# A change to a kernel

A Trainium2 kernel in raw Bass. Each change is traced through the code before it is run; then its result is given, and at the end why.

## The inputs

From the reference program:

~~~python
D_MODEL = 1024
BATCH = 1
SEQ = 256
DEPTH = 2
GRID_W = 64
CTX_LEN = 256
HEAD_DIM = 64
ROPE_BASE = 10000.0
NORM_EPS = 1e-6
NEG_INF = -1e30
Q_BLOCK = 128
DIFF_HEADS = 4
DIFF_WIDTH = DIFF_HEADS * 2 * HEAD_DIM
NA_HEADS = 8
NA_WIDTH = NA_HEADS * HEAD_DIM
NA_MAX_ROWS = 8
NA_COLS = 16
AB_Q_COLS = DIFF_WIDTH + NA_WIDTH
AB_IN = 3 * DIFF_WIDTH + 3 * NA_WIDTH
AB_OUT = DIFF_WIDTH + NA_WIDTH
GQA_HEADS = 16
GQA_KV_HEADS = 4
GQA_GROUP = GQA_HEADS // GQA_KV_HEADS
SWA_WINDOW = 128
C_Q_COLS = GQA_HEADS * HEAD_DIM
C_KV_COLS = GQA_KV_HEADS * HEAD_DIM
C_IN = C_Q_COLS + 2 * C_KV_COLS
FFN_HIDDEN = (8 * D_MODEL + 3 * 256 - 1) // (3 * 256) * 256
N_EVEN = (DEPTH + 1) // 2
N_ODD = DEPTH // 2
DEPTH_2 = 4
N_MIXERS = 3
MEM_LEN = 256
BLOCK = 128
ROPE_THETA = 10000.0
NEG = -1e30
LN_EPS = 1e-5
RMS_EPS = 1e-6
A_HEADS = 16
A_KV_HEADS = 4
A_HEAD_DIM = 64
A_WINDOW = 128
LRU_WIDTH = D_MODEL
LRU_BLOCKS = 4
LRU_BLOCK_W = LRU_WIDTH // LRU_BLOCKS
LRU_CONV = 4
LRU_C = 8.0
def setup_inputs(seed=0):
    out = dict(first_inputs(seed))
    for name, value in second_inputs(seed + 1).items():
        if name != "x":
            out[name + "_2"] = value
    return out
def setup_inputs(seed=0):
    import zlib
    import numpy as np
    out = dict(_drawn_inputs(seed))
    spreads = {}
    factors = {'norm_g': 8.0,
     'diff_lambda': 8.0,
     'diff_sub_g': 8.0,
     'na_rpb': 8.0,
     'attn_sinks': 8.0,
     'final_g': 5.481,
     'a_sinks_2': 7.629,
     'b_conv_b_2': 8.0,
     'b_b_rgate_2': 38.513,
     'b_b_igate_2': 8.0,
     'c_q_norm_2': 8.0,
     'c_kv_norm_2': 8.0,
     'f_conv_b_2': 8.0}
    for name, (base, spread) in spreads.items():
        noise = np.random.default_rng([zlib.crc32(name.encode()), seed]).standard_normal(out[name].shape)
        drawn = base * np.exp(spread * noise) if base else spread * noise
        out[name] = jnp.asarray(drawn.astype(out[name].dtype))
    for name, factor in factors.items():
        out[name] = (out[name] * factor).astype(out[name].dtype)
    return out
~~~

## The kernel

This version passes the check below. Parts that the changes do not touch are left out, as marked.

~~~python
import math
from contextlib import ExitStack
import numpy as np
import concourse.bass as bass
from concourse import mybir
P = 128
T = 256
D = 1024
KD = D // P
UNIT = 1024
UC = UNIT // KD
RING = 4
# ... lines 13 to 43 left out
    at, n = {}, 0
    for name, size in sizes:
        at[name] = n
# ... lines 47 to 88 left out
    at, n = {}, 0
    for name, size in stages:
        at[name] = n
# ... lines 92 to 95 left out
class Ledger:
    def __init__(self):
        self.at = {}
# ... lines 99 to 102 left out
    def mark(self, semaphore, *event):
        name = self.name_of[id(semaphore)]
        self.count[name] += 1
        self.at[event] = (name, self.count[name])
        return semaphore, 1
    def when(self, *event):
        if event not in self.at:
            if self.final:
                raise KeyError(event)
            return next(iter(self.semaphores.values())), 1
        name, value = self.at[event]
        return self.semaphores[name], value
def write_program(nc, ins, out, ledger):
# ... lines 116 to 120 left out
    mark, when = ledger.mark, ledger.when
    with ExitStack() as ctx:
        def sb(name, cols, dt=fp32):
            return ctx.enter_context(nc.sbuf_tensor(name, [P, cols], dt))
        xt = sb("xt", 8 * 2 * T)
        high = sb("high", 8 * 2 * T, fp32r)
        low = sb("low", 8 * 2 * T, fp32r)
        qt = sb("qt", 8 * 2 * T)
# ... lines 129 to 146 left out
        soft = sb("soft", 112)
        neg_sinks = sb("neg_sinks", 48)
        ones = sb("ones", P)
        mean_of = sb("mean_of", P)
# ... lines 151 to 156 stand in the diff
            semaphores[name] = ctx.enter_context(nc.semaphore(name))
            return semaphores[name]
        loaded = [sem(f"unit_loaded_{s}") for s in range(RING)]
        unit_high = sem("unit_high")
# ... lines 161 to 167 left out
        proj_ready = sem("proj_ready")
        stats_ready = sem("stats_ready")
# ... lines 170 to 177 left out
        dve_done = sem("dve_done")
# ... lines 179 to 187 left out
        ledger.begin(semaphores)
        def X(k, s, n=T):
            return xt[:, 2 * T * k + T * s:2 * T * k + T * s + n]
# ... lines 191 to 196 left out
        def Q2(k):
            return qt[:, 2 * T * k:2 * T * (k + 1)]
        def K2(k):
            return kt[:, 2 * T * k:2 * T * (k + 1)]
        def Q1(k):
            return qt[:, T * k:T * (k + 1)]
# ... lines 203 to 208 left out
        def const(name, n, at=0):
            return consts[:, CONSTS[name] + at:CONSTS[name] + at + n]
        def sq(k):
            return scr[:, T * k:T * (k + 1)]
        def sq2(k):
# ... lines 214 to 222 left out
        def whole(buffer, u):
# ... lines 224 to 381 left out
        with nc.Block() as block:
            @block.sync
            def _(sp):
                sp.dma_start(cols[:, :], ins["cols"]).then_inc(columns_loaded, 16)
                stream = ins["units"]
                for u in range(RING):
                    sp.dma_start(whole(ring, u), stream[u]).then_inc(loaded[u], 16)
# ... lines 389 to 394 left out
                for u in range(rounds * RING, N_UNITS):
                    sp.wait_ge(unit_ready, u + 1 - RING)
                    sp.dma_start(whole(ring, u), stream[u]).then_inc(loaded[u % RING], 16)
                for k in range(KD):
                    sp.wait_ge(*when("final", "x", k))
                    sp.dma_start(out[k], X(k, 0)).then_inc(stored, 16)
                sp.wait_ge(stored, 16 * KD)
            @block.tensor
            def _(pe):
                reader = {}
                state = {"owed": 0}
                def claim(b):
                    if b in reader:
                        pe.wait_ge(*when(*reader.pop(b)))
# ... lines 409 to 476 left out
                def ada_products(l, g, u, part=range(4)):
                    if 0 in part:
                        claim(7)
                    for e in part:
# ... lines 481 to 489 left out
                    if 3 in part:
                        mm.then_inc(*mark(proj_ready, "ada", l, g))
                        reader[7] = ("ada_rows", l, g)
                def ada_turn(l, g):
# ... lines 494 to 498 left out
                    reader[7] = ("ada_colsread", l, g)
                def rotate(st, m, src):
                    b = 4 + m % 2
                    claim(b)
                    pe.wait_ge(*when(st, "out", m))
                    pe.matmul(banks[b][:, 0:T], const("swap", P), src, start=True, stop=True
                              ).then_inc(*mark(rot_ready, st, "rot", m))
                    reader[b] = (st, "rotread", m)
                def stats(st, src, tiles=KD, mean=False, part=None):
                    weights = (mean_of if mean else ones)[:, :]
                    for k in (range(tiles) if part is None else part):
                        if k == 0:
                            claim(7)
                        if mean:
                            pe.wait_ge(*when(st, "z", k))
                            pe.matmul(banks[7][:, 0:T], weights, src(k), start=(k == 0),
                                      stop=(k == tiles - 1), skip_group_check=True)
                        pe.wait_ge(*when(st, "sq", k))
                        mm = pe.matmul(banks[7][:, T:2 * T], weights, sq(k), start=(k == 0 and not mean),
                                       stop=(k == tiles - 1), skip_group_check=True)
                    if k == tiles - 1:
                        mm.then_inc(*mark(stats_ready, st, "stats"))
                        reader[7] = (st, "statsread")
                def stats_both(st, part=range(KD)):
                    for k in part:
                        if k == 0:
                            claim(7)
                        pe.wait_ge(*when(st, "sq", k))
                        mm = pe.matmul(banks[7][:, :], ones[:, :], sq2(k), start=(k == 0), stop=(k == KD - 1))
# ... lines 528 to 542 stand in the diff
                    last = len(items) - 1
                    turn = turn_plan(items, SUB_TURNS if st == "at0" else [])
                    def turn_bank(*key):
                        claim(turn[key])
# ... lines 547 to 554 left out
                    def scores(s, a):
                        if s > last:
# ... lines 557 to 564 left out
                        for i in range(2):
                            b, at = score_bank(s, a, i, shallow)
                            if shallow or i == 0:
                                claim(b)
                            parts = list(zip(h["q"][i], h["k"][i]))
                            for n, (q, k) in enumerate(parts):
                                mm = pe.matmul(banks[b][:, at:at + d["nk"][i]], q, k, start=(n == 0),
                                               stop=(n == len(parts) - 1))
                            if shallow or i == 1:
                                mm.then_inc(*mark(scores_ready, st, "scores", s, a, i))
                            reader[b] = (st, "exp", s, a, i)
                    def transposes(s, a):
                        d = items[s]
                        for n, (aa, blocks) in enumerate(fulls(d)):
# ... lines 579 to 586 left out
                            reader[b] = (st, "ptout", s, n)
                    def values(s):
# ... lines 589 to 591 left out
                        claim(b)
# ... lines 593 to 645 left out
                def ffn(name, src, ready):
# ... lines 647 to 650 left out
                    def gate_up(r, t, halves=(0, 1)):
                        if t >= 2:
                            pe.wait_ge(hid_ready, r * BODY + (base + t - 1))
                        for half in halves:
                            u = u0 + 3 * t + half - 1
                            pe.wait_ge(unit_ready, r * (3 * BODY) + (u + 1))
                            for k in range(KD):
                                one, mm = product(banks[4 + t % 2][:, T * half:T * (half + 1)], unit(u, k * P, P),
                                                  src(k), k == 0, k == KD - 1)
# ... lines 660 to 662 left out
                    def down(r, t, first=False, last=False):
                        u = u0 + 3 * t + (3 if last else 4)
                        if last:
# ... lines 666 to 668 left out
                        for mo in range(KD):
                            one, mm = product(banks[mo // 2][:, T * (mo % 2):T * (mo % 2) + T], unit(u, P * mo, P),
                                              hid_split(t), first and mo % 2 == 0, last, skip_group_check=True)
                            if mo == 0:
                                one.then_inc(unit_used, 1)
                            if last and mo % 2 == 1:
                                mm.then_inc(*mark(y_ready, name, "y", mo // 2))
                                reader[mo // 2] = (name, "zpair", mo // 2)
                    for k in range(KD):
                        pe.wait_ge(*when(*ready(k)))
                        for m in range(3):
                            if k == 0:
                                wait_unit(u0 + m)
                            one, mm = product(banks[4 + m // 2][:, T * (m % 2):T * (m % 2) + T], unit(u0 + m, k * P, P),
                                              src(k), k == 0 and m != 1, k == KD - 1, skip_group_check=True)
# ... lines 684 to 688 left out
                    for b in range(4):
                        claim(b)
# ... lines 691 to 695 left out
                    down(0, FT - 1, last=True)
                    state["owed"] = 1
                pe.wait_ge(*when("cond4"))
                pe.wait_ge(*when("ones"))
                for g in range(4):
# ... lines 701 to 704 left out
                    if g == 1:
                        stats_both("n0")
                project("ab", UNITS["ab"], 16, split(0, 2 * T), 2 * T, ready=lambda k: ("n01", "h", k))
                project_v("ab", UNITS["ab"] + 16, 4, tokens(0, 2 * T), 4)
                for m in ROT0:
                    rotate("ab", m, (Q2 if m < 8 else K2)(m % 8)[:, 0:T])
                ab_needs = [("ab", "rope", m) for m in ROT0] + [("ab", "out", 15), ("ab", "vout", 15)]
# ... lines 712 to 718 stand in the diff
                project("c_k", UNITS["c_in"], 2, split(0, 2 * T), 2 * T, ready=lambda k: ("n11", "h", k))
                for m in range(2):
                    rotate("c_k", m, K2(m)[:, 0:T])
                project_v("c_v", UNITS["c_in"] + 2, 1, tokens(0, 2 * T), 4)
                project("c_q", UNITS["c_in"] + 4, 8, split(0), T)
                for m in range(8):
                    rotate("c_q", m, Q1(m))
                c_needs = ([("c_q", "rope", m) for m in range(8)]
# ... lines 727 to 733 stand in the diff
                project_v("mem", UNITS["mem"] + 8, 4, tokens(0), 2)
                for l in range(LAYERS2):
                    xin = lambda k: X(k, 0)
                    xready = (lambda k: ("last1", "x", k)) if l == 0 else (lambda k, l=l: (f"ln{l - 1}2", "x", k))
# ... lines 738 to 752 left out
                    elif kind == 1:
# ... lines 754 to 756 left out
                        for n in range(16):
# ... lines 758 to 762 left out
                            claim(b)
# ... lines 764 to 773 left out
                            reader[b] = (st, "gateout", n)
                        project(st + "g2", UNITS[st + "_gate2"], 6, split(0), T)
                        attended = lambda k, st=st: (st + "y", "y", k)
                    else:
# ... lines 778 to 780 left out
                        stats(st + "cq", None, tiles=3)
                        stats(st + "ckv", None, tiles=2)
# ... lines 783 to 789 left out
                        for n in range(4):
                            t, u = n % 2, UNITS[st + "_ukv"] + 2 + n // 2
                            wait_unit(u)
                            claim(n)
# ... lines 794 to 799 left out
                            mm.then_inc(*mark(proj_ready, st, "v", n))
                            reader[n] = (st, "vout", n)
                        needs = ([(st + "uq", "rope", 8 + m) for m in range(4)]
                                 + [(st + "d", "rope", 5), (st + "uq", "out", 7), (st + "uk", "out", 7), (st, "vout", 3)])
# ... lines 804 to 816 stand in the diff
            def _(act):
                act.dma_start(consts[:, :], ins["consts"]).then_inc(consts_loaded, 16)
                act.dma_start(xt[:, :], ins["x"]).then_inc(x_loaded, 16)
                fed = [0]
                def feed(u):
                    while fed[0] < min(u + RING, N_UNITS):
# ... lines 823 to 826 left out
                        act.activation(whole(ring_high, v), whole(ring, v), ACT.Copy).then_inc(unit_high, 1)
# ... lines 828 to 835 left out
                def high_of(st, event, src, s=0, tiles=KD, at=0):
                    for k in range(tiles):
                        act.wait_ge(*when(st, event, k))
                        act.activation(hi(at + k, s), src(k), ACT.Copy).then_inc(*mark(act_done, st, "high", k))
# ... lines 840 to 855 left out
                def squares(st, src, tiles=KD, u0=None):
                    for k in range(tiles):
# ... lines 858 to 860 left out
                        act.activation(sq(k), src(k), ACT.Square).then_inc(*mark(act_done, st, "sq", k))
# ... lines 862 to 864 left out
                def squares_both(st, u0=None):
                    for k in range(KD):
# ... lines 867 to 870 left out
                        act.activation(sq2(k), X2(k), ACT.Square).then_inc(*mark(act_done, st, "sq", k))
# ... lines 872 to 889 left out
                def attention(st, items, ada=None):
                    shallow = ada is not None
                    ahead = 1 if shallow else 2
                    last = len(items) - 1
# ... lines 894 to 978 left out
                def ffn(name, aside=None):
# ... lines 980 to 982 left out
                    def tile(r, n):
                        b = banks[4 + n % 2]
                        def feed_tile(units):
                            for e in units:
# ... lines 987 to 989 left out
                                act.activation(whole(ring_high, u), whole(ring, u), ACT.Copy).then_inc(unit_high, 1)
# ... lines 991 to 1067 left out
                for l in range(LAYERS2):
# ... lines 1069 to 1074 left out
                    elif kind == 1:
# ... lines 1076 to 1096 left out
                        for m in range(8):
                            r_t = qt[:, T * m:T * (m + 1)]
# ... lines 1099 to 1102 left out
                        act.activation(qt[:, 2048:4096], qt[:, 2048:4096], ACT.Sqrt).then_inc(*mark(act_done, st, "mult"))
                        gelu(st + "g2", range(2, 8), u2)
                        high_of(st + "y", "value", lambda m: K1(m))
                    else:
# ... lines 1107 to 1109 left out
                        for name, m0, tiles in (("cq", 0, 3), ("ckv", 3, 2)):
                            if m0:
                                act.wait_ge(*when(st + "cq", "stats"))
                            for k in range(tiles):
                                act.wait_ge(*when(st + "d", "out", m0 + k))
                                act.activation(sq(k), spare(m0 + k), ACT.Square
                                               ).then_inc(*mark(act_done, st + name, "sq", k))
# ... lines 1117 to 1122 left out
                    for i in range(2):
                        squares(f"ln{l}{i}", lambda k: X(k, 0), u0=UNITS[st + "_out" if i == 0 else f"x{l}_out"])
                        root(f"ln{l}{i}")
                        affine(f"ln{l}{i}", 3 * l + i)
# ... lines 1127 to 1130 left out
                    squares(f"ln{l}2", lambda k: X(k, 0))
                    root(f"ln{l}2")
                    affine(f"ln{l}2", 3 * l + 2)
            @block.vector
            def _(dve):
# ... lines 1136 to 1140 left out
                def evacuate_v(st, tiles, dst):
                    for n in range(tiles):
                        dve.wait_ge(*when(st, "v", n))
                        d = dst(n)
                        dve.tensor_copy(d, banks[n % 4][:, 0:d.shape[1]]).then_inc(*mark(dve_done, st, "vout", n))
                def rope(st, m, x, kind):
                    b = 4 + m % 2
                    dve.wait_ge(*when(st, "rot", m))
                    s = scr[:, 4096 + T * (m % 4):4096 + T * (m % 4) + T]
                    dve.tensor_tensor(s, banks[b][:, 0:T], const("sin" + kind, T), ALU.mult
# ... lines 1151 to 1156 stand in the diff
                    dve.wait_ge(*when(st, "stats"))
                    b = banks[7]
                    if mean:
                        link(dve.tensor_copy(mu[:, :], b[:, 0:T]))
                        link(dve.tensor_tensor(var[:, T:2 * T], mu[:, :], mu[:, :], ALU.mult))
                        dve.tensor_tensor(var[:, 0:T], b[:, T:2 * T], var[:, T:2 * T], ALU.subtract
                                          ).then_inc(*mark(dve_done, st, "statsread"))
                        dve.wait_ge(*when(st, "statsread"))
                        dve.tensor_scalar(var[:, 0:T], var[:, 0:T], 0.0, eps, ALU.max, ALU.add
                                          ).then_inc(*mark(dve_done, st, "var"))
                        for k in range(2):
                            centre(st, k)
                    else:
                        dve.tensor_scalar(var[:, 0:T], b[:, T:2 * T], 1.0 / dim, eps, ALU.mult, ALU.add
                                          ).then_inc(*mark(dve_done, st, "var"))
                        ledger.at[(st, "statsread")] = ledger.at[(st, "var")]
                    dve.wait_ge(*when(st, "root"))
                    link(dve.reciprocal(rstd[:, 0:T], rstd[:, 0:T]))
                def norm_both(st):
                    dve.wait_ge(*when(st, "stats"))
                    dve.tensor_scalar(var[:, :], banks[7][:, :], 1.0 / D, EPS_RMS, ALU.mult, ALU.add
                                      ).then_inc(*mark(dve_done, st, "var"))
                    ledger.at[(st, "statsread")] = ledger.at[(st, "var")]
# ... lines 1180 to 1182 left out
                def scaled(st, l, which, s, part, at=0, tiles=range(KD)):
                    first, end = tiles[0], tiles[-1] + 1
                    for k in range(first, end + 2):
                        if k < end:
                            dve.scalar_tensor_tensor(out=tmp(k), in0=X(k, s), scalar=gain(l, which, s, k),
                                                     in1=rstd[:, at:at + T], op0=ALU.mult, op1=ALU.mult
                                                     ).then_inc(*mark(dve_done, st, "t", k))
                        if k >= first + 2:
                            j = k - 2
                            dve.wait_ge(*when(st, "high", j))
                            dve.scalar_tensor_tensor(out=lo(j, s), in0=tmp(j), scalar=mod(l, part, j, s),
                                                     in1=hi(j, s).bitcast(fp32), op0=ALU.add, op1=ALU.subtract
                                                     ).then_inc(*mark(dve_done, st, "h", j))
                def scaled_both(st, l, which, part):
                    for i in range(2 * KD + 2):
                        k, s = i // 2, i % 2
                        if k < KD:
                            dve.scalar_tensor_tensor(out=tmp(k, s), in0=X(k, s), scalar=gain(l, which, s, k),
                                                     in1=rstd[:, T * s:T * (s + 1)], op0=ALU.mult, op1=ALU.mult
                                                     ).then_inc(*mark(dve_done, f"{st}{s}", "t", k))
                        if i >= 2:
                            j = k - 1
                            dve.wait_ge(*when(f"{st}{s}", "high", j))
                            dve.scalar_tensor_tensor(out=lo(j, s), in0=tmp(j, s), scalar=mod(l, part, j, s),
                                                     in1=hi(j, s).bitcast(fp32), op0=ALU.add, op1=ALU.subtract
                                                     ).then_inc(*mark(dve_done, f"{st}{s}", "h", j))
                def low_of(st, event, src, s=0, tiles=KD, at=0, part=None):
                    for k in part or range(tiles):
                        dve.wait_ge(*when(st, "high", k))
                        dve.tensor_tensor(lo(at + k, s), src(k), hi(at + k, s).bitcast(fp32), ALU.subtract
                                          ).then_inc(*mark(dve_done, st, event, k))
                def centred(st):
                    for k in range(KD + 2):
                        if k < KD:
                            dve.wait_ge(*when(st, "c", k))
                            dve.tensor_tensor(tmp(k), tmp(k), rstd[:, 0:T], ALU.mult
                                              ).then_inc(*mark(dve_done, st, "t", k))
                        if k + 2 < KD:
                            centre(st, k + 2)
                        if k >= 2:
                            j = k - 2
# ... lines 1224 to 1235 stand in the diff
                        dve.scalar_tensor_tensor(out=X(k, s), in0=banks[k // 2][:, T * (k % 2):T * (k % 2 + 1)],
                                                 scalar=mod(l, 5, k, s), in1=X(k, s), op0=ALU.mult, op1=ALU.add
                                                 ).then_inc(*mark(dve_done, st, "z", k))
                        ledger.at[(name, "zpair", k // 2)] = ledger.at[(st, "z", k)]
                def residual(st, src):
                    for k in range(KD):
                        dve.wait_ge(*when(src, "proj", k))
# ... lines 1243 to 1248 stand in the diff
                        dve.scalar_tensor_tensor(out=X(k, 0), in0=X(k, 0), scalar=ALPHA,
                                                 in1=banks[k // 2][:, T * (k % 2):T * (k % 2 + 1)],
                                                 op0=ALU.mult, op1=ALU.add).then_inc(*mark(dve_done, st, "z", k))
                        ledger.at[(name, "zpair", k // 2)] = ledger.at[(st, "z", k)]
                def attention(st, items, ada=None):
                    shallow = ada is not None
                    ahead = 1 if shallow else 2
                    last = len(items) - 1
                    turn = turn_plan(items, SUB_TURNS if st == "at0" else [])
                    def lowest(s, a):
                        if s > last:
# ... lines 1260 to 1270 left out
                        for i in range(2):
# ... lines 1272 to 1274 left out
                            if width[i] < d["nk"][i]:
                                m = dve.tensor_reduce(one(NR if partly else NB, s, a, i),
                                                      banks[b][:, at + width[i]:at + d["nk"][i]], AX.X, ALU.min)
                        if partly:
                            link(m)
                        if h["masks"] is not None:
                            for i in range(2):
                                b, at = score_bank(s, a, i, shallow)
                                x = banks[b][:, at:at + width[i]]
                                m = dve.tensor_tensor_reduce(x, x, h["masks"][i], 1.0,
                                                             one(NR, s, a, i) if partly else floor,
                                                             ALU.add, ALU.min, one(NB, s, a, i))
                        m.then_inc(*mark(dve_done, st, "nb", s, a))
                    def out_pt(s, a):
                        d = items[s]
                        for n, (aa, blocks) in enumerate(fulls(d)):
                            if aa == a and not on_scalar(d, n):
                                dve.wait_ge(*when(st, "pt", s, n))
                                dve.tensor_copy(probs_t(n, 0, P * len(blocks)),
                                                banks[turn[s, n]][:, 0:P * len(blocks)]
                                                ).then_inc(*mark(dve_done, st, "ptout", s, n))
                    def reciprocals(s):
# ... lines 1297 to 1299 left out
                        if d["heads"][0]["sink"] is not None:
                            dve.wait_ge(*when(st, "es", s, n - 1))
                            link(dve.tensor_tensor(four(SM, s), four(SM, s), four(ES, s), ALU.add))
# ... lines 1303 to 1308 left out
                    def normalise(s):
# ... lines 1310 to 1314 left out
                        if d["diff"]:
                            h, m = d["diff"]
                            parts = b[:, :].rearrange("p (i a v) -> p i a v", a=2, v=P)
# ... lines 1318 to 1323 left out
                            j.then_inc(*mark(dve_done, "sub", "a", m, h))
# ... lines 1325 to 1328 left out
                        dve.tensor_tensor(o_sb(s, 0, width).rearrange("p (g v) -> p g v", v=dv),
                                          b[:, 0:width].rearrange("p (g v) -> p g v", v=dv),
                                          rc.unsqueeze(2).to_broadcast([P, 2 * n, dv]), ALU.mult
                                          ).then_inc(*mark(dve_done, st, "onorm", s))
                    def out_low(s):
                        d = items[s]
                        if not d["diff"]:
                            dve.wait_ge(*when(st, "ohigh", s))
                            dve.tensor_tensor(tiles_in(low, d), in_bank(turn[s, "ot"], len(d["tiles"])),
                                              tiles_in(high, d).bitcast(fp32), ALU.subtract
                                              ).then_inc(*mark(dve_done, st, "o", s))
                    def sub_low(n):
                        d = diff_pair(n)
                        dve.wait_ge(*when("sub", "high", n))
                        dve.scalar_tensor_tensor(out=tiles_in(low, d), in0=in_bank(turn["sub", n], 2),
                                                 scalar=small[:, 1:2], in1=tiles_in(high, d).bitcast(fp32),
                                                 op0=ALU.mult, op1=ALU.subtract
                                                 ).then_inc(*mark(dve_done, "sub", "done", n))
# ... lines 1347 to 1349 left out
                    for s in range(last + 1):
# ... lines 1351 to 1364 left out
                        if st == "at0" and s == SUB_ROOT - 1:
                            dve.wait_ge(*when("sub", "ss", 1, 3))
                            dve.tensor_scalar(soft[:, SS:SS + 16], soft[:, SS:SS + 16], 1.0 / P, EPS_RMS, ALU.mult, ALU.add
                                              ).then_inc(*mark(dve_done, "sub", "var"))
                        if st == "at0" and s == SUB_ROOT:
                            dve.wait_ge(*when("sub", "root"))
                            dve.reciprocal(soft[:, SR:SR + 16], soft[:, SR:SR + 16]
                                           ).then_inc(*mark(dve_done, "sub", "rstd"))
# ... lines 1373 to 1376 left out
                def ffn(name, aside=None):
                    base = ffn_base(name)
                    def tile(r, n):
# ... lines 1380 to 1382 left out
                        else:
# ... lines 1384 to 1387 left out
                            for tap in (1, 0):
                                for half in range(2):
# ... lines 1390 to 1394 left out
                                    dve.scalar_tensor_tensor(out=dst[:, lag:T], in0=b[:, T * half:T * half + T - lag],
                                                             scalar=cols[:, bass.ds(r * BODY + w, 1)], in1=dst[:, lag:T],
                                                             op0=ALU.mult, op1=ALU.add).then_inc(conv_step, 1)
# ... lines 1398 to 1415 left out
                def modulations(l, g):
                    dve.wait_ge(*when("ada_colsread", l, g))
                    parts = ada_cols[:, :].rearrange("p (m e s) -> p m e s", e=2, s=2)
# ... lines 1419 to 1422 left out
                    dve.tensor_tensor(dst, sm(88, 0, 8).rearrange("p (m s) -> p m s", s=2),
                                      bias.unsqueeze(2).to_broadcast([P, 4, 2]), ALU.add
                                      ).then_inc(*mark(dve_done, "mods", l, g))
# ... lines 1426 to 1445 left out
                parts = cond4[:, 0:4 * KD].rearrange("p (k e s) -> p k e s", e=2, s=2)
# ... lines 1447 to 1449 left out
                dve.tensor_tensor(parts[:, :, 1, :], whole_cond, parts[:, :, 0, :].bitcast(fp32), ALU.subtract
                                  ).then_inc(*mark(dve_done, "cond4"))
                la = COLS["diff_lambda"]
                for e in range(2):
                    i = dve.tensor_tensor_reduce(rstd[:, 64 * e:64 * e + 64], cols[:, la + 128 * e:la + 128 * e + 64],
                                                 cols[:, la + 128 * e + 64:la + 128 * e + 128], 1.0, 0.0, ALU.mult,
                                                 ALU.add, small[:, 4 + e:5 + e])
                i.then_inc(*mark(dve_done, "lam_dots"))
                dve.wait_ge(*when("lam_exp"))
                link(dve.tensor_tensor(LAM, small[:, 3:4], small[:, 2:3], ALU.subtract))
                link(dve.tensor_scalar(LAM, LAM, -LAM_INIT, None, ALU.add))
# ... lines 1461 to 1465 left out
                ledger.at[("lru_abs",)] = ("dve_step", steps_done[0])
                dve.wait_ge(*when("lru_exp"))
                dve.tensor_scalar(sm(LRU_C, 0, 8), sm(LRU_NC, 0, 8), 1.0, None, ALU.add
                                  ).then_inc(*mark(dve_done, "lru_exp1"))
                dve.wait_ge(*when("lru_ln"))
                link(dve.tensor_tensor(sm(LRU_C, 0, 8), sm(LRU_NC, 0, 8), sm(80, 0, 8), ALU.add))
# ... lines 1472 to 1488 left out
                for h in range(8):
                    b = nbias[:, 384 * h:384 * (h + 1)]
                    i = dve.scalar_tensor_tensor(out=b, in0=b, scalar=-1.0, in1=const("na", 384),
                                                 op0=ALU.mult, op1=ALU.add)
# ... lines 1493 to 1499 left out
                for k in range(KD):
                    dve.wait_ge(*when("ab_out", "proj", k))
                    for s in range(2):
                        dve.scalar_tensor_tensor(out=X(k, s), in0=banks[k % 4][:, T * s:T * (s + 1)],
# ... lines 1504 to 1509 stand in the diff
                def other_stream(n):
                    if n == 0:
                        invert(1)
                    scaled("f01", 0, 1, 1, 3, at=T, tiles=range(4 * n, 4 * n + 4))
# ... lines 1514 to 1521 left out
                for m in range(2):
                    rope("c_k", m, K2(m)[:, 0:T], "_ax")
                evacuate_v("c_v", 4, lambda n: V(n, 0, 256, 256))
                for m in range(8):
# ... lines 1526 to 1532 stand in the diff
                scaled("f10", 1, 1, 0, 3)
                ffn("ffn_x1")
                gated_ffn("last1", "ffn_x1", 1, 0)
                low_of("mem", "h", lambda k: vt[:, T * k:T * (k + 1)])
                norm("last1", D, EPS_RMS)
                for k in range(KD):
                    dve.scalar_tensor_tensor(out=X(k, 0), in0=X(k, 0), scalar=col("final_g", k), in1=rstd[:, 0:T],
                                             op0=ALU.mult, op1=ALU.mult).then_inc(*mark(dve_done, "last1", "value", k))
                evacuate_v("mem", 8, lambda n: mem_v(n % 2, 256 * (n // 2), 256 * (n // 2) + 256))
                low_of("last1", "x", lambda k: X(k, 0))
                for l in range(LAYERS2):
# ... lines 1544 to 1552 left out
                    elif kind == 1:
                        st = f"b{l}"
                        cw = COLS["conv_w"]
                        for m in range(8):
                            b, u = banks[m % 4], K1(m)
                            dve.wait_ge(*when(st + "u", "proj", m))
                            link(dve.tensor_scalar(u, b[:, 0:T], cols[:, cw + 24 + m:cw + 25 + m], col("conv_b", m),
                                                   ALU.mult, ALU.add))
                            for lag in (1, 2, 3):
                                w = cw + 8 * (3 - lag) + m
                                i = dve.scalar_tensor_tensor(out=u[:, lag:T], in0=b[:, 0:T - lag], scalar=cols[:, w:w + 1],
                                                             in1=u[:, lag:T], op0=ALU.mult, op1=ALU.add)
                                if lag < 3:
                                    link(i)
                            i.then_inc(*mark(dve_done, st, "u", m))
                            ledger.at[(st + "u", "out", m)] = ledger.at[(st, "u", m)]
                        low_of(st, "usplit", K1, s=1)
                        for m in range(8):
# ... lines 1571 to 1573 left out
                            dve.scalar_tensor_tensor(out=ti, in0=ti, scalar=1.0, in1=K1(m), op0=ALU.add, op1=ALU.mult
                                                     ).then_inc(*mark(dve_done, st, "iu", m))
                        for m in range(8):
                            a, th, s2 = Q1(m), qt[:, 2048 + T * m:2048 + T * (m + 1)], vt[:, T * m:T * (m + 1)]
                            dve.wait_ge(*when(st, "a", m))
                            link(dve.tensor_tensor(s2, a, a, ALU.mult))
                            dve.scalar_tensor_tensor(out=th, in0=s2, scalar=1.0, in1=th, op0=ALU.add, op1=ALU.mult
                                                     ).then_inc(*mark(dve_done, st, "1-a2", m))
                        dve.wait_ge(*when(st, "mult"))
                        dve.wait_ge(*when(st, "iu", 7))
                        for m in range(8):
                            ti, mult = kt[:, 2048 + T * m:2048 + T * (m + 1)], qt[:, 2048 + T * m:2048 + T * (m + 1)]
# ... lines 1586 to 1590 left out
                            dve.tensor_tensor(K1(m), h, vt[:, 2048 + T * m:2048 + T * (m + 1)], ALU.mult
                                              ).then_inc(*mark(dve_done, st + "y", "value", m))
# ... lines 1593 to 1595 left out
                    else:
                        st = f"m{l}"
                        rope(st + "d", 5, K1(8), "")
                        for name, m0, tiles, at, w in (("cq", 0, 3, 0, "q_norm"), ("ckv", 3, 2, 4, "kv_norm")):
                            norm(st + name, P * tiles, EPS_RMS)
                            for k in range(tiles):
                                c = vt[:, 2048 + T * (m0 + k):2048 + T * (m0 + k + 1)]
                                dve.scalar_tensor_tensor(out=tmp(m0 + k), in0=c, scalar=col(w, k), in1=rstd[:, 0:T],
                                                         op0=ALU.mult, op1=ALU.mult
                                                         ).then_inc(*mark(dve_done, st + name, "t", k))
# ... lines 1606 to 1668 left out
def weight_units(x):
    parts = {}
# ... lines 1671 to 1716 left out
    for name, at in UNITS.items():
        for i, part in enumerate(parts.get(name, [])):
            stream[at + i, :, :part.shape[1]] = part
    return stream
def column_table(x):
# ... lines 1722 to 1726 left out
    parts = dict(
# ... lines 1728 to 1746 left out
def kernel(**inputs):
# ... lines 1748 to 1759 left out
    ledger = Ledger()
    for final in (False, True):
        ledger.final = final
# ... lines 1763 to 1770 left out
~~~

## The check

Each version is built for the chip and then run in the instruction-level simulator with its race detector on. The run must end, and the outputs must be finite and agree with the reference within bounds. A version can fail by a data race, a semaphore race, a deadlock, NaN or inf, wrong values, a read of memory that it has not written, or a refusal by the build. The simulator fills memory that was never written with NaN and refuses most reads of bytes that still belong to an earlier tile.

## Change 1, to the kernel above

~~~diff
--- before.py
+++ after.py
@@ -151,6 +151,7 @@
         rstd = sb("rstd", 2 * T)
         mu = sb("mu", T)
         var = sb("var", 2 * T)
+        sums = qt[:, 0:2 * T]
         banks = [ctx.enter_context(nc.psum_tensor(f"bank{b}", [P, 512], fp32)) for b in range(8)]
         semaphores = {}
         def sem(name):
@@ -528,15 +529,32 @@
                     if k == KD - 1:
                         mm.then_inc(*mark(stats_ready, st, "stats"))
                         reader[7] = (st, "statsread")
-                def behind(sums):
+                def stats_summed(st, src, mean=False, n=T):
+                    weights = (mean_of if mean else ones)[:, :]
+                    squares = banks[7][:, 2 * T - n:2 * T]
+                    last = KD - 1
                     def after(m):
-                        if m >= 2:
-                            sums([m - 2])
-                        if m == KD - 1:
-                            sums([KD - 2, KD - 1])
+                        if m < last:
+                            return
+                        claim(7)
+                        if mean:
+                            pe.wait_ge(*when(st, "zsum"))
+                            pe.matmul(banks[7][:, 0:T], weights, sums[:, 0:T], start=True, stop=False,
+                                      skip_group_check=True)
+                        pe.wait_ge(*when(st, "sqsum"))
+                        pe.matmul(squares, weights, sums[:, 2 * T - n:2 * T], start=not mean, stop=False,
+                                  skip_group_check=True)
+                        if mean:
+                            pe.wait_ge(*when(st, "z", last))
+                            pe.matmul(banks[7][:, 0:T], weights, src(last), start=False, stop=True,
+                                      skip_group_check=True)
+                        pe.wait_ge(*when(st, "sq", last))
+                        pe.matmul(squares, weights, (sq if n == T else sq2)(last), start=False, stop=True,
+                                  skip_group_check=True).then_inc(*mark(stats_ready, st, "stats"))
+                        reader[5] = (st, "sqsum")
+                        reader[6] = (st, "sqsum")
+                        reader[7] = (st, "statsread")
                     return after
-                def stats_behind(st, src, mean=False):
-                    return behind(lambda part: stats(st, src, mean=mean, part=part))
                 def attention(st, items, needs, ada=None):
                     shallow = ada is not None
                     ahead = 1 if shallow else 2
@@ -712,7 +730,7 @@
                 attention("at0", steps_at0(), ab_needs, ada=ADA0)
                 project("ab_out", UNITS["ab_out"], 8, split(0, 2 * T), 2 * T,
                         ready=lambda k: ("sub", "done", 2 + k // 2) if k < 4 else ("at0", "o", 8 + k),
-                        after=behind(lambda part: stats_both("f0", part)))
+                        after=stats_summed("f0", None, n=2 * T))
                 ffn("ffn_x0", split(0), lambda k: ("f00", "h", k))
                 ffn("ffn_c0", split(1), lambda k: ("f01", "h", k))
                 stats_both("n1")
@@ -727,7 +745,7 @@
                            + [("c_k", "rope", 1), ("c_k", "out", 1), ("c_v", "vout", 3)])
                 attention("at1", gqa_items(512, band_masks, False, COLS["sinks_c"]), c_needs, ada=ADA1)
                 project("c_out", UNITS["c_out"], 8, split(0), T, ready=lambda k: ("at1", "o", k),
-                        after=stats_behind("f10", None))
+                        after=stats_summed("f10", None))
                 ffn("ffn_x1", split(0), lambda k: ("f10", "h", k))
                 project("mem", UNITS["mem"], 8, split(0), T, ready=lambda k: ("mem", "h", k))
                 stats("last1", None)
@@ -804,13 +822,13 @@
                         attention(st + "t", mla_items(), needs)
                         attended = lambda k, st=st: (st + "t", "o", k // 2)
                     project(st + "o", UNITS[st + "_out"], 8, split(0), T, ready=attended,
-                            after=stats_behind(f"ln{l}0", xin, True))
+                            after=stats_summed(f"ln{l}0", xin, True))
                     project(f"x{l}q", UNITS[f"x{l}_q"], 8, split(0), T, ready=lambda k, l=l: (f"ln{l}0", "x", k))
                     mem_needs = [(f"x{l}q", "out", 7)] + ([("mem", "out", 7), ("mem", "vout", 7)] if l == 0 else [])
                     attention(f"x{l}t", mem_items(), mem_needs)
                     project(f"x{l}o", UNITS[f"x{l}_out"], 8, split(0), T,
                             ready=lambda k, l=l: (f"x{l}t", "o", k // 2),
-                            after=stats_behind(f"ln{l}1", xin, True))
+                            after=stats_summed(f"ln{l}1", xin, True))
                     ffn(f"f{l}", split(0), lambda k, l=l: (f"ln{l}1", "x", k))
                     stats(f"ln{l}2", xin, mean=True)
             @block.scalar
@@ -1151,6 +1169,22 @@
                                       ).then_inc(*mark(dve_done, st, "rotread", m))
                     link(dve.tensor_tensor(x, x, const("cos" + kind, T), ALU.mult))
                     dve.tensor_tensor(x, x, s, ALU.add).then_inc(*mark(dve_done, st, "rope", m))
+                def gather(st, k, mean=False, n=T):
+                    if k == KD - 1:
+                        return
+                    whole = sums[:, 2 * T - n:2 * T]
+                    parts = [("zsum", X(k, 0), banks[5][:, 0:T], sums[:, 0:T])] if mean else []
+                    parts.append(("sqsum", (sq if n == T else sq2)(k), banks[6][:, 0:n], whole))
+                    for name, x, held, final in parts:
+                        if name == "sqsum":
+                            dve.wait_ge(*when(st, "sq", k))
+                        if k == 0:
+                            i = dve.tensor_copy(held, x)
+                        else:
+                            i = dve.tensor_tensor(final if k == KD - 2 else held, held, x, ALU.add)
+                        i.then_inc(*mark(dve_done, st, name if k == KD - 2 else name + "_part", k))
+                        if k == KD - 2:
+                            ledger.at[(st, name)] = ledger.at[(st, name, k)]
                 def centre(st, k):
                     dve.tensor_tensor(tmp(k), X(k, 0), mu[:, :], ALU.subtract).then_inc(*mark(dve_done, st, "c", k))
                 def norm(st, dim, eps, mean=False):
@@ -1224,12 +1258,14 @@
                             dve.wait_ge(*when(st, "high", j))
                             dve.tensor_tensor(lo(j, 0), X(j, 0), hi(j, 0).bitcast(fp32), ALU.subtract
                                               ).then_inc(*mark(dve_done, st, "x", j))
-                def gated(st, src, l, part, s):
+                def gated(st, src, l, part, s, summed=False):
                     for k in range(KD):
                         dve.wait_ge(*when(src, "proj", k))
                         dve.scalar_tensor_tensor(out=X(k, s), in0=banks[k % 4][:, T * s:T * (s + 1)],
                                                  scalar=mod(l, part, k, s), in1=X(k, s), op0=ALU.mult, op1=ALU.add
                                                  ).then_inc(*mark(dve_done, st, "z", k))
+                        if summed:
+                            gather(st, k)
                 def gated_ffn(st, name, l, s):
                     for k in range(KD):
                         dve.wait_ge(*when(name, "y", k // 2))
@@ -1243,6 +1279,7 @@
                         dve.scalar_tensor_tensor(out=X(k, 0), in0=X(k, 0), scalar=ALPHA, in1=banks[k % 4][:, 0:T],
                                                  op0=ALU.mult, op1=ALU.add).then_inc(*mark(dve_done, st, "z", k))
                         ledger.at[(src, "out", k)] = ledger.at[(st, "z", k)]
+                        gather(st, k, mean=True)
                 def residual_ffn(st, name):
                     for k in range(KD):
                         dve.wait_ge(*when(name, "y", k // 2))
@@ -1504,6 +1541,7 @@
                                                  scalar=mod(0, 2, k, s), in1=X(k, s), op0=ALU.mult, op1=ALU.add
                                                  ).then_inc(*mark(dve_done, f"f0{s}", "z", k))
                     ledger.at[("ab_out", "out", k)] = ledger.at[("f01", "z", k)]
+                    gather("f0", k, n=2 * T)
                 norm_both("f0")
                 invert(0)
                 scaled("f00", 0, 1, 0, 3)
@@ -1526,7 +1564,7 @@
                     rope("c_q", m, Q1(m), "_ax")
                 attention("at1", gqa_items(512, band_masks, False, COLS["sinks_c"]), ada=ADA1)
                 gains_of(1, 1)
-                gated("f10", "c_out", 1, 2, 0)
+                gated("f10", "c_out", 1, 2, 0, summed=True)
                 for k in range(KD):
                     ledger.at[("c_out", "out", k)] = ledger.at[("f10", "z", k)]
                 norm("f10", D, EPS_RMS)
~~~

### Trace

1. Hunks in the diff's order.
- Allocation: `sums = qt[:, 0:2 * T]` is a view of columns 0 to 511 of `qt`; no new space.
- PE: `behind`/`stats_behind` become `stats_summed`, which acts only at m == 7. It uses bank 7, reads `sums` and the last tile, and sets readers of banks 5, 6 and 7.
- Three groups of call sites: `f0` (n = 512), `f10` (n = 256), and `ln{l}0`/`ln{l}1` (mean, n = 256).
- DVE: new `gather` keeps running sums in banks 5 (z) and 6 (squares), writes the finals to `sums`, and increments `dve_done`.
- DVE: `gated` gains `summed`. `gather` is called once per k: after z k in `gated` and in the ALPHA residual, and after both z instructions of that k in the ab_out loop.

2. Names and events. `gather` marks `(st, "zsum_part", k)` for k = 0..5 and `(st, "zsum", 6)` at k = 6, then aliases `ledger.at[(st, "zsum")] = ledger.at[(st, "zsum", 6)]`. The PE waits `when(st, "zsum")` and `when(st, "sqsum")`. On the first ledger pass an absent event yields a placeholder, and on the second it resolves. The printed calls to `behind` and `stats_behind` are all replaced. The names agree.

3. Operand legality. At k = 0 `tensor_copy(held, x)` is fp32 from SBUF to PSUM. At k = 1..5 `tensor_tensor(held, held, x, ALU.add)` has one PSUM and one SBUF input. At k = 6 the output is `sums` in SBUF. The PSUM page allows VectorE 4-byte writes and at most one PSUM tensor input, and both hold. Bank 6 with n = 512 fp32 is 2048 bytes, exactly one bank. No refusal arises here.

4. Accumulation bits in bank 7. In the mean case the first matmul, on columns 0:256, has `start=True`, which clears the bits of the whole bank. `squares` is 256:512 with `start=not mean`, which is False, so it overwrites on clear bits. The two last-tile matmuls then add with start False. For `f0`, `squares` is 0:512 with start True, then one add. For `f10`, 256:512 with start True, then one add. The total is tiles 0..6 through `sums` plus tile 7, the same sum of eight tiles. The arithmetic closes.

5. Does writing `sums` over `qt` hurt a live query? The write is at k = 6, after DVE has waited on `when(src, "proj", 6)`. The PE issues that projection after every scores matmul that reads q, and matmuls complete in program order. The later writers of q shown by name (`c_q`, `x{l}q`) come from projections queued after the PE's reads of `sums`. The lines evacuating those projections are left out, but their data cannot exist before those PE reads. That suspicion closes on PE order.

6. Banks 5 and 6 at k = 0. DVE's first write to them follows `proj` 0. The projection's `ready` events are the last outputs of the attention (`"o"`, `("sub", "done", ...)`), which need exps, ptouts and value reads to have finished. Projections use `banks[k % 4]`, so nothing of the PE's targets 5 or 6 meanwhile. Afterwards `reader[5] = (st, "sqsum")` holds back the next claimant, such as the ffn on banks 4 and 5. `sqsum` at k = 6 is DVE's increment after `zsum`, so it covers both banks.

7. Deadlock? DVE at k = 0: z 0 incremented, then wait `sq` 0. ACT's square 0 needs z 0, which is already issued. Middle, k = 3: z 3, wait `sq` 3, and so on. PE stays free up to m = 7: its bank for projection 4 needs z 0, for 7 needs z 3. ACT's feeding inside `squares` is left out. With the PE blocked only after projection 7, the printed waits form no cycle. At m = 7 PE waits `sqsum` (k = 6), then z 7 and `sq` 7, for which DVE needs `proj` 7, already issued.

8. Same-engine dependences in `gather` without mean (`f0`, `f10`). At k the sequence is z k, `wait_ge(sq k)`, then the op on bank 6. ACT's `sq` k follows z k's increment, so the previous bank 6 op, queued and counted earlier on `dve_done`, is complete too: value z k needs every earlier increment. So the read of `held` at k is ordered after its write at k − 1. These two sites close on that wait.

9. The mean case: is `X(k, 0)` ordered before the z-sum reads it? In the residual, z k is
`dve.scalar_tensor_tensor(out=X(k, 0), ...).then_inc(*mark(dve_done, st, "z", k))`, and the next instruction on DVE is, for k = 0, `dve.tensor_copy(banks[5][:, 0:T], X(0, 0))`. The list `parts` puts `zsum` first, and the only wait in `gather` is under `if name == "sqsum":`. So nothing stands between the write of the 256 columns of X(0, 0) and their read. The VectorE page states that the drain does not make a same-engine read-after-write safe and that a semaphore (or an intervening op) is what removes it; there is not even an intervening op here.

10. Could some other line give the order? Between the two instructions only `ledger.at[(src, "out", k)] = ...` executes, which is Python bookkeeping and emits nothing. The `proj` k wait precedes z k, so it cannot cover it. The untouched code treats such pairs as needing a wait: `link(...)` wraps `mu` before its use, `dve.wait_ge(*when(st, "statsread"))` sits before the second op on `var`, and `centred` waits `when(st, "c", k)` before it touches `tmp(k)`. The suspicion stays open for every k = 0..6.

11. The chain in bank 5 at k = 1: `tensor_tensor(held, held, X(1, 0))` reads what zsum 0 wrote. Waits since then: `sq` 0 (which needs z 0, counted before zsum 0), and `proj` 1. Neither waits for zsum 0's increment. The intervening ops are the bank 6 copy and z 1, so on silicon the data probably lands, but no semaphore orders it. This is a second unordered pair of the same kind.

12. Does the PE's read stay correct? It waits `zsum`, `sqsum`, z 7 and `sq` 7, each a proper completion increment. The fault is confined to DVE against itself.

13. Weighing. Space, legality, bits, names and waits between engines close. `f0` and `f10`, met first, look ordered because their only reads follow the `sq` wait. The first `ln00` site reads X(0, 0) in the instruction directly behind its writer with no wait, on every schedule, with bank 5's chain behind it. The forecast is that the race detector reports the unordered DVE write and read of `xt` in the mean path, before any value could be compared.

Verdict before the run: it fails with a data race (chance of passing: 5 in 100).

### Result

The version failed with a data race.

~~~text
RaceCondition: Single-core race (core 0)
READ(xt) without proper synchronization with prior op WRITE(xt) which is DVE instruction #1018, but this READ is only synchronized with DVE instructions through #1017.
Prior Instruction I-19028 : DVE TensorScalarPtr wait:S[proj_ready]>=139 out=[dt.float32@xt_set:[[4096, 128], [1, 256]]] in=[dt.float32@xt_set:[[4096, 128], [1, 256]], 1.681792830507429, dt.float32@bank0_set:[[512, 128], [1, 256]]] op0=AluOpType.mult reverse0=False op1=AluOpType.add reverse1=False apply_transpose=False is_tensor_scalar_addr=False is_scalar_tensor_tensor=True is_tensor_tensor_scan=False negate_second_output=False  update:S[dve_done]++1
Current Instruction I-19029 : DVE TensorCopy out=[dt.float32@bank5_set:[[512, 128], [1, 256]]] in=[dt.float32@xt_set:[[4096, 128], [1, 256]]]  update:S[dve_done]++1
~~~

## Trying a fix

Steps 9 to 11 found this. I-19028, DVE instruction #1018, is z 0; I-19029, the copy into `bank5`, reads `xt` synchronized only through #1017. A wait on `z` k must precede each `zsum` op, which also orders bank 5's chain. `f0` and `f10` have no `zsum`.

~~~diff
--- before.py
+++ after.py
@@ -1177,6 +1177,5 @@
                     parts.append(("sqsum", (sq if n == T else sq2)(k), banks[6][:, 0:n], whole))
                     for name, x, held, final in parts:
-                        if name == "sqsum":
-                            dve.wait_ge(*when(st, "sq", k))
+                        dve.wait_ge(*when(st, "sq" if name == "sqsum" else "z", k))
                         if k == 0:
                             i = dve.tensor_copy(held, x)
~~~

The wait names the completion of z k, already issued on DVE, so it cannot block. Its `dve_done` count includes `zsum_part` k − 1, which closes bank 5's chain; the `sq` wait still orders bank 6. No space or increment is added. What remains is a fault that the stopped run hid: the left-out layer code may use `qt` or banks 5 and 6 in an unseen way. Passing is likely. Chance of passing: 88 in 100.

The patched version passed the check.

The run confirms the wait for the reported pair, in the simulator, not on a chip. That the `z` k wait also orders bank 5's chain follows from the shared `dve_done` count; no run tested that alone. It cures the fault without undoing a line of the change. The forecast's "cannot block" holds only of a deadlock: DVE does wait until z k completes.

## Why change 1 failed

The rule is the VectorE page's: queue order on DVE does not order a read after a write; a completion wait does. The passing kernel fed X(k, 0) to the PE, where `pe.wait_ge(*when(st, "z", k))` ordered it. Harm on a chip is unclear (not run): the page's measured stale cases are `[P,1]` scalar operands and a tile's tail, not a full 256-column copy.

The trace in hindsight. Step 9 decided it, and named the reported instruction pair and the missing wait.

Step 10 is false in a detail: "sits before the second op on `var`". In `norm`'s mean branch that wait precedes the third op on `var`, after the product and the subtraction.

Step 11's second fault, bank 5's chain, was not reported.

Step 6 is false for one kind of layer. Where `kind == 1` the output projection's `ready` is `attended = lambda k, st=st: (st + "y", "y", k)`, the gated recurrent output, not an attention output, so its argument from exps and value reads does not cover that site. Step 5 argues only about queries: in that layer columns 0 to 511 of `qt` are `Q1(0)` and `Q1(1)`, the recurrence's `a`, whose reads it does not cover.

Steps 6, 7 and 8 rested partly on left-out lines: the body of `project` and the waits inside the squares helpers. The report fell in the mean path; the patched version's run raised nothing elsewhere, which settles the doubts on deadlock, legality and values for the simulator alone.

To carry over. When a change makes a DVE instruction read what a DVE instruction earlier in its queue wrote, look for a wait that covers that write, or an explicit drain, on every branch, here the `zsum` branch as well as the `sqsum` one.
